# A change to a kernel

A Trainium2 kernel in raw Bass. Each change is traced through the code before it is run; then its result is given, and at the end why.

## The inputs

From the reference program:

~~~python
D_MODEL = 2048
BATCH = 1
SEQ = 256
DEPTH = 1
D_POOL = D_MODEL // 2
POOL_WINDOWS = (2, 4, 8, 16)
POOL_GROUPS = len(POOL_WINDOWS)
POOL_GW = D_POOL // POOL_GROUPS
D_HGRN = D_MODEL // 2
HGRN_HEAD_DIM = 128
HGRN_HEADS = D_HGRN // HGRN_HEAD_DIM
CHUNK = 64
D_IN = D_POOL + 4 * D_HGRN + 2 * D_MODEL
D_FF = ((8 * D_MODEL // 3 + 127) // 128) * 128
CONV_WIDTH = 3
PLE_DIM = 256
EPS = 1e-6
kernel_name = "hybrid_pool_hgrn2_gated_block"
_drawn_inputs = setup_inputs
def setup_inputs(seed: int = 0) -> dict:
    key = jax.random.key(seed)
    ks = jax.random.split(key, 24)
    f32 = jnp.float32
    def nrm(k, shape, scale):
        return jax.random.normal(k, shape, f32) * scale
    L = DEPTH
    return {
        "x": nrm(ks[0], (BATCH, SEQ, D_MODEL), 1.0),
        "p": nrm(ks[1], (DEPTH, BATCH, SEQ, PLE_DIM), 1.0),
        "ln_mix_w": 1.0 + nrm(ks[2], (L, D_MODEL), 0.02),
        "w_in": nrm(ks[3], (L, D_MODEL, D_IN), D_MODEL ** -0.5),
        "pool_mix_w": nrm(ks[4], (L, POOL_GROUPS, POOL_GW, POOL_GW), POOL_GW ** -0.5),
        "pool_scale": 1.0 + nrm(ks[5], (L, D_POOL), 0.02),
        "hgrn_lb_logits": nrm(ks[6], (DEPTH + 1, D_HGRN), 0.1),
        "hgrn_norm_w": 1.0 + nrm(ks[7], (L, D_HGRN), 0.02),
        "w_branch_a": nrm(ks[8], (L, D_POOL, D_MODEL), D_POOL ** -0.5),
        "w_branch_b": nrm(ks[9], (L, D_HGRN, D_MODEL), D_HGRN ** -0.5),
        "w_out": nrm(ks[10], (L, D_MODEL, D_MODEL), D_MODEL ** -0.5),
        "ln_ffn_w": 1.0 + nrm(ks[11], (L, D_MODEL), 0.02),
        "w_up": nrm(ks[12], (L, D_MODEL, 2 * D_FF), D_MODEL ** -0.5),
        "conv_w": nrm(ks[13], (L, CONV_WIDTH, 2 * D_FF), CONV_WIDTH ** -0.5),
        "conv_b": nrm(ks[14], (L, 2 * D_FF), 0.01),
        "w_down": nrm(ks[15], (L, D_FF, D_MODEL), D_FF ** -0.5),
        "ln_ple_w": 1.0 + nrm(ks[16], (L, D_MODEL), 0.02),
        "w_ple_gate": nrm(ks[17], (L, D_MODEL, D_MODEL), D_MODEL ** -0.5),
        "w_ple": nrm(ks[18], (L, PLE_DIM, D_MODEL), PLE_DIM ** -0.5),
        "ln_final_w": 1.0 + nrm(ks[19], (D_MODEL,), 0.02),
    }
def setup_inputs(seed=0):
    import zlib
    import numpy as np
    out = dict(_drawn_inputs(seed))
    spreads = {}
    factors = {'ln_mix_w': 3.473,
     'pool_scale': 59.1,
     'hgrn_norm_w': 78.232,
     'ln_ffn_w': 14.316,
     'conv_b': 27.988,
     'ln_ple_w': 200.0,
     'ln_final_w': 24.504,
     'w_ple_gate': 22.832,
     'p': 8.0,
     'w_ple': 8.0}
    for name, (base, spread) in spreads.items():
        noise = np.random.default_rng([zlib.crc32(name.encode()), seed]).standard_normal(out[name].shape)
        drawn = base * np.exp(spread * noise) if base else spread * noise
        out[name] = __import__('jax').numpy.asarray(drawn.astype(out[name].dtype))
    for name, factor in factors.items():
        out[name] = (out[name] * factor).astype(out[name].dtype)
    return out
~~~

## The kernel

This version passes the check below. Parts that the changes do not touch are left out, as marked.

~~~python
from contextlib import ExitStack
import concourse.bass as bass
import numpy as np
from concourse import mybir
ALU = mybir.AluOpType
ACT = mybir.ActivationFunctionType
AX_X = mybir.AxisListType.X
F32 = mybir.dt.float32
F32R = mybir.dt.float32r
I32 = mybir.dt.int32
P = 128
SEQ = 256
TB = SEQ // P
D = 2048
KD = D // P
# ... lines 16 to 25 left out
EPS = 1e-6
NCOL = 512
NQ = D // NCOL
FW = NCOL // 2
# ... lines 30 to 32 left out
RING = 4
LEAD = RING - 1
UK = KD // 2
# ... lines 36 to 38 left out
MIX = 10 * UK
# ... lines 40 to 49 left out
COL_Q, COL_F, COL_I, COL_G = (D_POOL + j * D_HGRN for j in range(4))
COL_GA = D_POOL + 4 * D_HGRN
COL_GB = COL_GA + D
PROJ = [c + NCOL * g for g in range(2) for c in (COL_Q, COL_F, COL_I, COL_G)] + [0, NCOL]
END = [UK * (c + 1) for c in range(10)]
# ... lines 55 to 71 left out
def chunk_end(c):
    if c < C_MIX:
        return END[c]
# ... lines 75 to 79 left out
        return up_slot(c - C_UP)
    if c < C_GATE:
# ... lines 82 to 89 stand in the diff
    + [(PV[g], f"pv{g}") for g in range(2)]
    + [(OBT[g], f"obT{g}") for g in range(2)]
    + [(END[8 + g] + 1 + 2 * k, f"{('band', 'mix')[k]}{g}") for g in range(2) for k in range(2)]
# ... lines 93 to 110 left out
SPLIT_TB = 3
# ... lines 112 to 116 left out
def build(nc, x, x_t, p_t, vecs, convs, w_in, pool_mix_w, w_branch_a, w_branch_b, w_out, w_up, w_down,
          w_ple_gate, w_ple, ln_final_w, ident_c, levels_c, band_c, out):
    with ExitStack() as ctx:
        def sem(name):
            return ctx.enter_context(nc.semaphore(name))
# ... lines 122 to 129 left out
        st = sb("st", [P, 4, TB])
# ... lines 131 to 134 left out
        junk = sb("junk", [P, NCOL])
        warm = sb("warm", [P, TB * 4])
        sb("fill", [P, FILL])
        x_tok = sb("x_tok", [P, TB, D])
        xT = sb("xT", [P, KD, 2, SEQ], F32R)
        xT_hi, xT_lo = xT[:, :, 0, :], xT[:, :, 1, :]
        raw = sb("raw", [P, RING, 2, NCOL])
        w_hi = sb("w_hi", [P, RING, 2, NCOL], F32R)
        w_lo = sb("w_lo", [P, RING, 2, NCOL], F32R)
        early = ExitStack()
        x_raw = sb("x_raw", [P, KD, SEQ], F32, early)
# ... lines 146 to 155 left out
        qT = sb("qT", [P, 4, SEQ], F32, hg)
# ... lines 157 to 190 left out
        lnf = sb("lnf", [P, D], F32, last)
# ... lines 192 to 195 left out
        raw_full = [sem(f"raw_full{r}") for r in range(RING)]
        hi_full = sem("hi_full")
# ... lines 198 to 205 stand in the diff
        xT_hi_ready, xT_ready = map(sem, ("xT_hi_ready", "xT_ready"))
        tok_ready = sem("tok_ready")
        qT_ready, sig_f, gate_lin, gate_f, log_f, b_ready = map(
            sem, ("qT_ready", "sig_f", "gate_lin", "gate_f", "log_f", "b_ready"))
        arg_ready, dec_ready, qk_ready = map(sem, ("arg_ready", "dec_ready", "qk_ready"))
        arg_part = sem("arg_part")
        sc_zero, sc_ready, scX_ready = map(sem, ("sc_zero", "sc_ready", "scX_ready"))
        v_ready, g_sig, g_ready = map(sem, ("v_ready", "g_sig", "g_ready"))
        o_ready, o_sq, o_sum, o_ms, o_root, o_rstd, o_gated, o_normed = map(
            sem, ("o_ready", "o_sq", "o_sum", "o_ms", "o_root", "o_rstd", "o_gated", "o_normed"))
        obT_hi_ready, obT_ready = map(sem, ("obT_hi_ready", "obT_ready"))
        dT_ready, yaT_hi_ready, yaT_ready = map(sem, ("dT_ready", "yaT_hi_ready", "yaT_ready"))
        gates_ready, gated, m_ready, mT_hi_ready, mT_ready = map(
            sem, ("gates_ready", "gated", "m_ready", "mT_hi_ready", "mT_ready"))
        x_new, sq_ready, ms_sum, ms_ready, root_ready, rstd_ready = map(
            sem, ("x_new", "sq_ready", "ms_sum", "ms_ready", "root_ready", "rstd_ready"))
        z_half, z_read, z_ready, conv0, conv1, conv2, sig_u, prod_u, act_ready, aT_hi_ready, aT_ready = map(
            sem, ("z_half", "z_read", "z_ready", "conv0", "conv1", "conv2", "sig_u", "prod_u", "act_ready", "aT_hi_ready", "aT_ready"))
        pT_hi_ready, pT_ready, sig_ready, emb_ready, y_pre = map(
            sem, ("pT_hi_ready", "pT_ready", "sig_ready", "emb_ready", "y_pre"))
# ... lines 226 to 231 left out
        w_in_v, w_a_v, w_b_v, w_out_v = map(row_tiles, (w_in, w_branch_a, w_branch_b, w_out))
        w_up_v, w_down_v, w_pg_v, w_ple_v = map(row_tiles, (w_up, w_down, w_ple_gate, w_ple))
        def aux_flat(name):
            return aux[:, AUX[name] % 2, :]
        def aux_blocks(name, n=4):
            return aux[:, AUX[name] % 2, 0:n * SEQ].rearrange("p (b t) -> p b t", t=SEQ)
        def aux_arrived(eng, name, it=None):
            eng.wait_ge(aux_ready, plus(AUX[name] + 1, 2, it))
        def chunk_done(eng, c, it=None):
            eng.wait_ge(units_done, plus(chunk_end(c), 2 * UK, it))
        def main_acc(c, tb, width=NCOL):
# ... lines 243 to 248 left out
        def cols(n):
            return slice(n * NCOL, (n + 1) * NCOL)
# ... lines 251 to 258 left out
        def _(sp):
            def slot_split(u, it=None):
                if u >= RING:
                    sp.wait_ge(lo_full, plus(u - RING + 1, 2 * UK, it))
            def rows(u, w, k, col):
                slot_split(u)
                n = min(2, w.shape[1] - k)
                sp.dma_start(raw[:, u % RING, 0:n, :], w[:, k:k + n, col:col + NCOL]).then_inc(raw_full[u % RING], 32)
            def up_unit(u, k, col, width, it=None):
                def src(c):
                    at = slice(c, c + width) if it is None else bass.ds(it * (2 * FW) + c, width)
                    return w_up_v[:, k:k + 2, at]
                slot_split(u, it)
# ... lines 272 to 293 stand in the diff
                    sp.dma_start(band[:], band_c).then_inc(late_in, 16)
                    sp.dma_start(mixw[:].rearrange("p g a n -> p (g a) n"),
                                 pool_mix_w[0].rearrange("g (a p) n -> p (g a) n", p=P)).then_inc(late_in, 16)
            u = MIX
            for n in range(NQ):
                for w, k, col in ((w_in_v, UK, COL_GA), (w_in_v, UK, COL_GB), (w_a_v, UB, 0), (w_b_v, UB, 0)):
                    for i in range(k):
                        rows(u, w, 2 * i, col + n * NCOL)
# ... lines 302 to 348 left out
        def _(pe):
            def main_released(c):
# ... lines 351 to 358 left out
                elif c < C_UP:
                    pe.wait_ge(x_new, 2 * (c - C_WOUT + 1))
                elif c < C_DOWN:
                    pe.wait_ge(z_read, c - C_UP + 2)
                elif c < C_GATE:
                    pe.wait_ge(x_new, 2 * (NQ + c - C_DOWN + 1))
                else:
                    pe.wait_ge((sig_ready, emb_ready)[(c - C_GATE) % 2], 2 * ((c - C_GATE) // 2 + 1))
# ... lines 367 to 373 stand in the diff
                elif kind == "diag":
                    pe.wait_ge(sc_ready, 8 * g + 1)
                elif kind == "prod" and name[-1] != "8":
                    pe.wait_ge(sc_ready, 8 * g + 1 + int(name[-1]))
                elif kind == "prod":
                    pe.wait_ge(scX_ready, g + 1)
                elif kind == "pv":
# ... lines 381 to 389 left out
                elif name[:3] == "x1T":
                    pe.wait_ge(xT_ready, 4 * (NQ + g + 1))
# ... lines 392 to 398 left out
            def row_tile(u, c, i, n, hi, lo, k, a, tb, width=NCOL, tiles=2):
                acc = main_acc(c, tb, width)
                th = hi[:, k + a, tb * P:(tb + 1) * P]
                tl = lo[:, k + a, tb * P:(tb + 1) * P]
                wh = w_hi[:, u % RING, a, 0:width]
                wl = w_lo[:, u % RING, a, 0:width]
                first, end = i == 0 and a == 0, i == n - 1 and a == tiles - 1
                pe.matmul(acc, th, wh, start=first, stop=False)
                pe.matmul(acc, th, wl, start=False, stop=False)
                return pe.matmul(acc, tl, wh, start=False, stop=end)
            def unit(u, c, i, n, hi, lo, k, it=None, width=NCOL, tiles=2):
                pe.wait_ge(lo_full, plus(u + 1, 2 * UK, it))
                for a in range(tiles):
                    for tb in range(TB):
                        mm = row_tile(u, c, i, n, hi, lo, k, a, tb, width, tiles)
                mm.then_inc(units_done, 1)
            def first_row_tile():
# ... lines 416 to 425 stand in the diff
                for tb in range(TB):
                    pe.matmul(main_acc(0, tb), tl[tb], wh, start=False, stop=False)
            def first_unit():
                first_row_tile()
                pe.wait_ge(xT_ready, 2)
                pe.wait_ge(lo_full, 1)
                for tb in range(TB):
                    mm = row_tile(0, 0, 0, UK, xT_hi, xT_lo, 0, 1, tb)
                mm.then_inc(units_done, 1)
            def chunk_unit(u, c, i, n, hi, lo, k, **more):
                if i == 0 and c >= 2:
                    main_released(c - 2)
                unit(u, c, i, n, hi, lo, k, **more)
                for name in AUX_AT.get(u, ()):
                    side(name)
            def up_rows(j, u, i, it=None, blocks=4):
                pe.wait_ge(lo_full, plus(u + 1, 2 * UK, it))
# ... lines 443 to 446 left out
                for a in range(2):
                    k = 2 * i + a
                    for b in range(blocks):
                        pe.matmul(up_acc(j, b), w_hi[:, u % RING, a, b * P:(b + 1) * P],
                                  xT[:, k, :, :].rearrange("p h t -> p (h t)"), start=(k == 0), stop=False)
                    for b in range(blocks):
# ... lines 453 to 458 stand in the diff
                    mm = pe.transpose(aux_flat("rB")[:, tb * P:(tb + 1) * P], rstd[:, 1, tb:tb + 1].to_broadcast([P, P]), ident[:])
                mm.then_inc(aux_ready, 1)
            def transposes(name, src, n=4):
                dst = aux_blocks(name)
                for b in range(n):
                    for tb in range(TB):
                        mm = pe.transpose(dst[:, b, tb * P:(tb + 1) * P], src(b, tb), ident[:])
                mm.then_inc(aux_ready, 1)
# ... lines 467 to 470 left out
            def score_diag(g):
# ... lines 472 to 474 left out
                for h in range(4):
                    for t in range(TB):
                        o, s = (2 * h + t) * P, slice(t * P, (t + 1) * P)
                        mm = pe.matmul(flat[:, o:o + P], kT[:, h, s], qT[:, h, s], start=True, stop=True)
                mm.then_inc(aux_ready, 1)
            def score_level(g, l):
                pe.wait_ge(qk_ready, 8 * g + l)
                flat, e = aux_flat(f"prod{g}.{l}"), dec[:, l % 2, :]
                for h in range(4):
                    for t in range(TB if l < 8 else 1):
# ... lines 485 to 490 left out
                        mm = pe.matmul(flat[:, o:o + n], e[:, a:a + P], right, start=True, stop=True)
                mm.then_inc(aux_ready, 1)
            def read_out(g):
# ... lines 494 to 497 left out
                for h in range(4):
# ... lines 499 to 502 left out
                    mm = pe.matmul(o, scT[:, 2 * h + 1, :], v_tok[:, 1, hc], start=False, stop=True)
                mm.then_inc(aux_ready, 1)
            def pool_means(g):
# ... lines 506 to 508 left out
                for b in range(4):
                    w, bc = 2 * g + b // 2, slice(b * P, (b + 1) * P)
                    pe.matmul(dst[:, b, :], tok[:, 0, bc], band[:, w, 0:2 * P], start=True, stop=False)
                    mm = pe.matmul(dst[:, b, P:2 * P], tok[:, 1, bc], band[:, w, 2 * P:3 * P], start=False, stop=True)
                mm.then_inc(aux_ready, 1)
            def pool_mix(g):
                pe.wait_ge(dT_ready, g + 1)
                dst = aux_blocks(f"mix{g}")
                for b in range(4):
                    w, o = 2 * g + b // 2, (b % 2) * P
                    for a in range(2):
                        mm = pe.matmul(dst[:, b, :], mixw[:, w, a, o:o + P], dT[:, 2 * (b // 2) + a, :],
                                       start=(a == 0), stop=(a == 1))
                mm.then_inc(aux_ready, 1)
            def side(name):
# ... lines 524 to 533 left out
                elif name[:4] == "prod":
                    score_level(int(name[4]), int(name[6]))
                elif name[:2] == "pv":
                    read_out(int(name[2]))
                elif name[:3] == "obT":
                    pe.wait_ge(o_normed, int(name[3]) + 1)
                    transposes(name, tok_block(o_heads))
                elif name[:4] == "band":
# ... lines 542 to 547 stand in the diff
                elif name[:3] == "x1T":
                    pe.wait_ge(x_new, 2 * (int(name[3]) + 1))
                    transposes(name, x_block(int(name[3])))
                elif name[:3] == "x2T":
# ... lines 552 to 556 left out
            def warm_up(n):
                for _ in range(n):
                    pe.matmul(main[:, 0, 0, 0:P], junk[:, 0:P], junk[:, 0:P], start=True, stop=True)
            pe.wait_ge(junk_set, 1)
            warm_up(11)
            u = 0
            first_unit()
            u = 1
# ... lines 565 to 572 stand in the diff
                                                  (yaT_hi, yaT_lo, UB), (obT_hi, obT_lo, UB))):
                    for i in range(nu):
                        if n == 0 and i == 0 and k >= 2:
                            pe.wait_ge((yaT_ready, obT_ready)[k - 2], 8)
                        chunk_unit(u, C_MIX + 4 * n + k, i, nu, hi, lo, 2 * i)
# ... lines 578 to 584 left out
            for i in range(UK):
                if i % 2 == 0:
                    pe.wait_ge(xT_ready, 4 * (NQ + i // 2 + 1))
# ... lines 588 to 616 left out
            for tb in range(TB):
                for j in range(SPLIT_TB):
                    pe.wait_ge(lo_full, u + j + 1)
                    for a in range(2):
                        i = UK - SPLIT_TB + j
                        mm = row_tile(u + j, c, i, UK, xT_hi, xT_lo, 2 * i, a, tb)
# ... lines 623 to 625 left out
                pe.wait_ge(lo_full, u + SPLIT_TB + 1)
                for a in range(2):
                    mm = row_tile(u + SPLIT_TB, c + 1, 0, 1, pT_hi, pT_lo, 0, a, tb)
                mm.then_inc(ple_done, 1)
        @block.scalar
        def _(ac):
            def split_hi(u, it=None):
                if u >= UNITS:
                    return
                ac.wait_ge(raw_full[u % RING], plus(32 * (u // RING + 1), 32 * (2 * UK // RING), it))
                if u >= RING:
                    ac.wait_ge(units_done, plus(u - RING + 1, 2 * UK, it))
                w = width_of(u, it)
                ac.activation(w_hi[:, u % RING, :, 0:w], raw[:, u % RING, :, 0:w], ACT.Copy).then_inc(hi_full, 1)
            def store(c, dst, norm, done, func=ACT.Copy):
                chunk_done(ac, c)
                ac.wait_ge(rstd_ready, norm + 1)
# ... lines 643 to 649 stand in the diff
                aux_arrived(ac, name)
# ... lines 651 to 661 stand in the diff
                ac.wait_ge(arg_ready, 8 * g + l)
                e = dec[:, l % 2, :]
# ... lines 664 to 667 left out
                elif l < 8:
                    ac.activation(e, e, ACT.Exp).then_inc(dec_ready, 1)
                else:
                    ev = e.rearrange("p (h c m) -> p h c m", h=4, m=CHUNK)
                    bv = bT[:].rearrange("p h (c m) -> p h c m", m=CHUNK)
                    ac.activation(ev[:, :, 0:2, :], ev[:, :, 0:2, :], ACT.Exp)
                    ac.activation(ev[:, :, 2, :], bv[:, :, 2, :], ACT.Exp)
# ... lines 675 to 685 stand in the diff
                    ac.activation(qT[:], aux_blocks(f"qT{g}"), ACT.Copy).then_inc(qT_ready, 1)
                if s == END[c + 1]:
                    aux_arrived(ac, f"qT{g}")
                    store(c + 1, lambda tb: tok[:, tb, :], 0, tok_ready)
                if s == END[c + 1] + 2:
                    aux_arrived(ac, f"fT{g}")
# ... lines 692 to 714 left out
            def pool_branch(g, s):
# ... lines 716 to 718 left out
                if s == END[8 + g] + 2:
# ... lines 720 to 722 left out
                    ac.activation(dT[:], aux_blocks(f"band{g}"), ACT.Copy).then_inc(dT_ready, 1)
            def up_post(j, i, it=None):
                nf = 2 if j else 1
                f0 = lambda f: slice(f, f + 1) if it is None else bass.ds(it * 4 + f, 1)
                if i == 0:
                    chunk_done(ac, C_UP + j, it)
                    ac.activation(z[:, 0:2 * nf, :], up_acc(j, slice(0, 2 * nf))[:, :, SEQ:NCOL], ACT.Copy).then_inc(z_half, 1)
# ... lines 730 to 739 left out
                if i == 6:
                    ac.wait_ge(act_ready, plus(j + 1, 2, it))
# ... lines 742 to 757 stand in the diff
                    if s == END[8 + g] + 4:
                        hi_blocks(f"mix{g}", yaT_hi, 4 * g, VCOL["pool_scale"] + 4 * g, yaT_hi_ready)
                    if s == OBT[g] + 1:
                        hi_blocks(f"obT{g}", obT_hi, 4 * g, VCOL["hgrn_norm"] + 4 * g, obT_hi_ready)
                for n in range(NQ):
# ... lines 763 to 768 left out
                    if s == merge_slot(n, 3) + 2:
                        aux_arrived(ac, f"mT{n}")
                        ac.activation(mT_hi[:, 4 * n:4 * n + 4, :], aux_blocks(f"mT{n}"), ACT.Copy).then_inc(mT_hi_ready, 1)
                    for norm, at, name, vec in ((1, out_slot(n), f"x1T{n}", "ln_ffn"), (2, down_slot(n), f"x2T{n}", "ln_ple")):
                        if s == at + 1:
                            ac.wait_ge(x_new, 2 * (NQ * (norm - 1) + n + 1))
# ... lines 775 to 786 left out
                if s == P_T + 1:
                    ac.wait_ge(p_in, 16)
                    ac.activation(pT_hi[:], p_raw[:], ACT.Copy).then_inc(pT_hi_ready, 1)
# ... lines 790 to 793 left out
            ac.wait_ge(vec_in, 16)
            x_hi(0)
# ... lines 796 to 803 stand in the diff
            for s in range(UP, UP + 2 * UK):
                slot(s)
            with ac.Fori(0, UP_PAIRS) as it:
                for j in (2, 3):
                    for i in range(UK):
                        split_hi(UP + j * UK + i + LEAD, it)
# ... lines 810 to 812 left out
            def end_gate(tb):
                ac.wait_ge(gate_done, tb + 1)
                if tb == 0:
                    ac.wait_ge(x_new, 2 * (3 * NQ - 1))
                ac.activation(sig_g[:, tb, :], main_acc(C_GATE + 2 * NQ - 2, tb), ACT.Sigmoid,
# ... lines 818 to 824 stand in the diff
                ac.activation(junk[:, 0:at.stop - at.start], x_tok[:, tb, at], ACT.Square,
                              accum_out=ssq_end[:, tb, b or 0:(b or 0) + 1]).then_inc(end_sq, 1)
            def end_scale(tb, at):
                ac.activation(x_tok[:, tb, at], x_tok[:, tb, at], ACT.Copy, scale=rstd[:, 3, tb:tb + 1]).then_inc(y_low, 1)
# ... lines 829 to 837 left out
            end_scale(1, cols(0))
            end_scale(1, cols(1))
        @block.vector
        def _(dve):
            def split_lo(u, it=None):
                if u >= UNITS:
                    return
                dve.wait_ge(hi_full, plus(u + 1, 2 * UK, it))
# ... lines 846 to 851 stand in the diff
                    dve.scalar_tensor_tensor(out=xT_lo[:, k, :], in0=x_raw[:, k, :], scalar=vecT[:, k:k + 1],
                                             in1=xT_hi[:, k, :].bitcast(F32), op0=ALU.mult, op1=ALU.subtract).then_inc(xT_ready, 1)
            def lo_blocks(name, lo, hi, first, vec, hi_done, done, count):
                for b in range(4):
                    dve.wait_ge(hi_done, count + 2 * (b // 2) + 2)
                    dve.scalar_tensor_tensor(out=lo[:, first + b, :], in0=aux_blocks(name)[:, b, :],
                                             scalar=vecT[:, vec + b:vec + b + 1], in1=hi[:, first + b, :].bitcast(F32),
                                             op0=ALU.mult, op1=ALU.subtract).then_inc(done, 1)
# ... lines 860 to 864 left out
            def rsqrt(ms, first, tmp, dst, done):
                step(dve.tensor_tensor(tmp, first, first, ALU.mult))
# ... lines 867 to 875 stand in the diff
                rsqrt(st[:, 1, :], st[:, 0, :], st[:, 3, :], rstd[:, norm, :], rstd_ready)
            def exponents(g, l):
                prev = f"prod{g}.{l - 2}" if l > 2 else ("obT0" if g else None)
                if prev:
                    aux_arrived(dve, prev)
                e = dec[:, l % 2, :]
                if l == 1:
                    ev, bv = halves(e, CHUNK), halves(bT_flat, CHUNK)
                    end = bv[:, :, 0, CHUNK - 1:CHUNK].to_broadcast([P, 8, CHUNK])
                    dve.tensor_tensor(ev[:, :, 0, :], end, bv[:, :, 0, :], ALU.subtract).then_inc(arg_ready, 1)
                elif l < 8:
# ... lines 887 to 890 left out
                    dve.tensor_tensor(ev[:, :, 1, :], bv[:, :, 1, :], ref, ALU.subtract).then_inc(arg_ready, 1)
# ... lines 892 to 964 left out
            def up_post(j, i, it=None):
                nf = 2 if j else 1
                f0 = lambda f: slice(f, f + 1) if it is None else bass.ds(it * 4 + f, 1)
                if i == 0:
# ... lines 969 to 972 left out
                    dve.tensor_tensor(zs, zs, rB[:].rearrange("p (b t) -> p b t", b=1).to_broadcast([P, 2 * nf, SEQ]),
                                      ALU.mult).then_inc(z_ready, 1)
# ... lines 975 to 986 left out
                if i == 4:
                    dve.wait_ge(sig_u, plus(j + 1, 2, it))
                    dve.wait_ge(prod_u, plus(j + 1, 2, it))
                    dve.tensor_tensor(act[:, 0:nf, :], act[:, 0:nf, :], act_sig[:, 0:nf, :], ALU.mult).then_inc(act_ready, 1)
                if i == 6:
                    dve.wait_ge(aT_hi_ready, plus(j + 1, 2, it))
# ... lines 993 to 1012 stand in the diff
                    if s == END[8 + g] + 4:
                        lo_blocks(f"mix{g}", yaT_lo, yaT_hi, 4 * g, VCOL["pool_scale"] + 4 * g, yaT_hi_ready, yaT_ready, 4 * g)
                    if s == OBT[g] + 1:
                        lo_blocks(f"obT{g}", obT_lo, obT_hi, 4 * g, VCOL["hgrn_norm"] + 4 * g, obT_hi_ready, obT_ready, 4 * g)
                for n in range(NQ):
                    for k, sig in ((2, sig_a), (3, sig_b)):
                        if s == merge_slot(n, k):
                            chunk_done(dve, C_MIX + 4 * n + k)
                            dve.wait_ge(gates_ready, 4 * n + 4)
                            for tb in range(TB):
                                dve.tensor_tensor(sig[:, tb, :], main_acc(C_MIX + 4 * n + k, tb), sig[:, tb, :], ALU.mult).then_inc(gated, 1)
                    if s == merge_slot(n, 3):
                        dve.wait_ge(gated, 4 * n + 4)
                        if n:
                            aux_arrived(dve, f"mT{n - 1}")
                        dve.tensor_tensor(m_tok[:], sig_a[:], sig_b[:], ALU.add).then_inc(m_ready, 1)
                    if s == merge_slot(n, 3) + 2:
                        dve.wait_ge(mT_hi_ready, n + 1)
                        dve.tensor_tensor(mT_lo[:, 4 * n:4 * n + 4, :], aux_blocks(f"mT{n}"),
                                          mT_hi[:, 4 * n:4 * n + 4, :].bitcast(F32), ALU.subtract).then_inc(mT_ready, 1)
                    for norm, c, at, name, vec in ((1, C_WOUT + n, out_slot(n), f"x1T{n}", "ln_ffn"),
                                                   (2, C_DOWN + n, down_slot(n), f"x2T{n}", "ln_ple")):
# ... lines 1035 to 1041 stand in the diff
                            mean_square(norm)
                            if norm == 2:
                                inverse_rms(norm)
                        if s == at + 2:
                            lo_blocks(name, xT_lo, xT_hi, 4 * n, VCOL[vec] + 4 * n, xT_hi_ready, xT_ready, 4 * (NQ * norm + n))
                    if s == ple_slot(n) and n < NQ - 1:
                        chunk_done(dve, C_GATE + 2 * n + 1)
                        for tb in range(TB):
                            dve.wait_ge(sig_ready, 2 * n + tb + 1)
                            dve.tensor_tensor(sig_g[:, tb, :], main_acc(C_GATE + 2 * n + 1, tb), sig_g[:, tb, :], ALU.mult).then_inc(emb_ready, 1)
                        for tb in range(TB):
                            dve.wait_ge(emb_ready, 2 * n + tb + 1)
                            dve.tensor_tensor(x_tok[:, tb, cols(n)], x_tok[:, tb, cols(n)], sig_g[:, tb, :], ALU.add).then_inc(x_new, 1)
# ... lines 1055 to 1064 stand in the diff
                if s == UP:
                    dve.wait_ge(conv_in, 16)
                if s == UP + 3:
                    inverse_rms(1)
                if s == UP + 6:
                    aux_arrived(dve, "rB")
                    dve.tensor_copy(rB[:], aux_flat("rB")[:, 0:SEQ]).then_inc(z_read, 1)
                if UP + UK <= s < UP + 2 * UK or DOWN <= s < DOWN + UK:
                    up_post((s - UP) // UK - 1, s % UK)
                if s == P_T + 1:
                    dve.wait_ge(pT_hi_ready, 1)
# ... lines 1076 to 1091 stand in the diff
                for j in (2, 3):
                    for i in range(UK):
                        split_lo(UP + j * UK + i + LEAD, it)
# ... lines 1095 to 1097 left out
            def end_embed(tb, at, count):
                sig = sig_g[:, tb, at]
                dve.tensor_tensor(sig, main[:, (C_GATE + 1) % 2, tb, at], sig, ALU.mult).then_inc(emb_ready, 1)
                dve.wait_ge(emb_ready, 2 * (NQ - 1) + count)
                xs = x_tok[:, tb, (NQ - 1) * NCOL + at.start:(NQ - 1) * NCOL + at.stop]
                dve.tensor_tensor(xs, xs, sig, ALU.add).then_inc(x_new, 1)
            def end_mean(tb, b, src, dst, count, done):
                dve.wait_ge(end_sq, count)
                dve.scalar_tensor_tensor(out=dst, in0=ssq_end[:, tb, b:b + 1], scalar=1.0 / D, in1=src,
                                         op0=ALU.mult, op1=ALU.add).then_inc(done, 1)
# ... lines 1108 to 1174 left out
def laid_out(inputs):
    v = {n: np.asarray(inputs[n]) for n in ("x", "p", "ln_mix_w", "ln_ffn_w", "ln_ple_w", "pool_scale", "hgrn_norm_w",
                                            "hgrn_lb_logits", "conv_w", "conv_b")}
    rows = [v[n].reshape(-1, P) for n in ("ln_mix_w", "ln_ffn_w", "ln_ple_w", "pool_scale", "hgrn_norm_w", "hgrn_lb_logits")]
# ... lines 1179 to 1190 left out
    return (np.eye(P, dtype=np.float32), np.stack(masks, 1).astype(np.float32),
            np.stack(bands, 1).astype(np.float32))
# ... lines 1193 to 1206 left out
~~~

## The check

Each version is built for the chip and then run in the instruction-level simulator with its race detector on. The run must end, and the outputs must be finite and agree with the reference within bounds. A version can fail by a data race, a semaphore race, a deadlock, NaN or inf, wrong values, a read of memory that it has not written, or a refusal by the build. The simulator fills memory that was never written with NaN and refuses most reads of bytes that still belong to an earlier tile. The race detector takes semaphore waits and drains, with what follows from them, as order. Queue order serves between TensorE's matmuls and transposes, except in the row-tile case below; on another engine it does not order a compute instruction's write after an earlier compute instruction's read, whatever the distance. It also counts as data races, when nothing orders them, two engines on one PSUM bank and 32-partition quadrant, reads included; two matmuls from different row tiles of one tiling mode into one bank and quadrant; and two Pool instructions in which different Q7 cores both read or both write the same 16 partitions, the cores being counted from each operand's start partition. A wait on an engine's compute instruction covers its earlier compute instructions. Most reads of SBUF or PSUM bytes last written under another tensor's name are refused, padding included.

## Change 1, to the kernel above

~~~diff
--- before.py
+++ after.py
@@ -82,8 +82,12 @@
         return down_slot(c - C_DOWN)
     return (gate_slot, ple_slot)[(c - C_GATE) % 2]((c - C_GATE) // 2)
 P_T = DOWN + 14
+X_TOK_AT = [20, 24, 28, 32]
+SQ_AT = 6
+MS_AT = SQ_AT + 4
+STORE0 = MS_AT + 3
 AUX_USES = sorted(
-    [(END[4 * g] + 2, f"qT{g}") for g in range(2)]
+    [(MS_AT, "ms"), (STORE0 + 1, "qT0"), (END[4] + 2, "qT1")]
     + [(END[4 * g + 1] + 1, f"fT{g}") for g in range(2)]
     + [(LEVEL0[g] + 1, f"diag{g}") for g in range(2)]
     + [(level_slot(g, l) + 3, f"prod{g}.{l}") for g in range(2) for l in range(1, 9)]
@@ -198,8 +202,10 @@
         lo_full = sem("lo_full")
         units_done = sem("units_done")
         aux_ready = sem("aux_ready")
-        x_in = [sem(f"x_in{i}") for i in range(4)]
-        junk_set, first_raw, first_hi, first_lo = map(sem, ("junk_set", "first_raw", "first_hi", "first_lo"))
+        x_in = [sem(f"x_in{i}") for i in range(UK)]
+        raw_half = [sem(f"raw_half{r}") for r in range(RING)]
+        junk_set, hi_half, lo_half = map(sem, ("junk_set", "hi_half", "lo_half"))
+        sq_part, sum_part = sem("sq_part"), sem("sum_part")
         const_in, vec_in, conv_in, tok_in, late_in, p_in, lnf_in, out_done = map(
             sem, ("const_in", "vec_in", "conv_in", "tok_in", "late_in", "p_in", "lnf_in", "out_done"))
         lb_ready, scan_keep_set, half_set = map(sem, ("lb_ready", "scan_keep_set", "half_set"))
@@ -272,22 +278,23 @@
                 sp.dma_start(raw[:, u % RING, :, 0:width], src(col)).then_inc(raw_full[u % RING], 16)
                 sp.dma_start(raw[:, u % RING, :, width:2 * width], src(D_FF + col)).then_inc(raw_full[u % RING], 16)
             x_v = x[0].rearrange("(b p) n -> p b n", p=P)
-            def x_piece(i, k, n):
-                sp.dma_start(x_raw[:, k:k + n, :], x_t[:, k:k + n, :]).then_inc(x_in[i], 16)
-            x_piece(0, 0, 2)
-            at = slice(PROJ[0], PROJ[0] + NCOL)
-            sp.dma_start(raw[:, 0, 0, :], w_in_v[:, 0, at]).then_inc(first_raw, 16)
-            sp.dma_start(raw[:, 0, 1, :], w_in_v[:, 1, at]).then_inc(raw_full[0], 32)
-            x_piece(1, 2, 2)
-            rows(1, w_in_v, 2, PROJ[0])
-            x_piece(2, 4, 4)
-            rows(2, w_in_v, 4, PROJ[0])
-            x_piece(3, 8, 8)
-            rows(3, w_in_v, 6, PROJ[0])
-            for u in range(4, MIX):
+            def x_piece(i):
+                sp.dma_start(x_raw[:, 2 * i:2 * i + 2, :], x_t[:, 2 * i:2 * i + 2, :]).then_inc(x_in[i], 16)
+            def half_rows(u):
+                slot_split(u)
+                at = slice(PROJ[0], PROJ[0] + NCOL)
+                sp.dma_start(raw[:, u % RING, 0, :], w_in_v[:, 2 * u, at]).then_inc(raw_half[u % RING], 16)
+                sp.dma_start(raw[:, u % RING, 1, :], w_in_v[:, 2 * u + 1, at]).then_inc(raw_full[u % RING], 32)
+            x_piece(0)
+            for u in range(UK):
+                half_rows(u)
+                if 0 < u < UK:
+                    x_piece(u)
+            for u in range(UK, MIX):
                 rows(u, w_in_v, 2 * (u % UK), PROJ[u // UK])
-                if u in (4, 5):
-                    sp.dma_start(x_tok[:, u - 4, :], x_v[:, u - 4, :]).then_inc(tok_in, 16)
+                if u in X_TOK_AT:
+                    n = X_TOK_AT.index(u)
+                    sp.dma_start(x_tok[:, :, cols(n)], x_v[:, :, cols(n)]).then_inc(tok_in, 16)
                 if u == 14:
                     sp.dma_start(convT[:], convs).then_inc(conv_in, 16)
                     sp.dma_start(levels[:], levels_c).then_inc(late_in, 16)
@@ -367,7 +374,9 @@
             def aux_released(name):
                 kind, g = name.rstrip("0123456789."), name.split(".")[0][-1:]
                 g = int(g) if g.isdigit() else 0
-                if kind == "qT":
+                if kind == "ms":
+                    pe.wait_ge(ms_ready, 1)
+                elif kind == "qT":
                     pe.wait_ge(qT_ready, g + 1)
                 elif kind == "fT":
                     pe.wait_ge(sig_f, 2 * (g + 1))
@@ -416,10 +425,10 @@
                 wh, wl = w_hi[:, 0, 0, :], w_lo[:, 0, 0, :]
                 th, tl = ([t[:, 0, tb * P:(tb + 1) * P] for tb in range(TB)] for t in (xT_hi, xT_lo))
                 pe.wait_ge(xT_hi_ready, 1)
-                pe.wait_ge(first_hi, 1)
+                pe.wait_ge(hi_half, 1)
                 for tb in range(TB):
                     pe.matmul(main_acc(0, tb), th[tb], wh, start=True, stop=False)
-                pe.wait_ge(first_lo, 1)
+                pe.wait_ge(lo_half, 1)
                 for tb in range(TB):
                     pe.matmul(main_acc(0, tb), th[tb], wl, start=False, stop=False)
                 pe.wait_ge(xT_ready, 1)
@@ -453,6 +462,11 @@
                         mm = pe.matmul(up_acc(j, b)[:, 0:SEQ], w_lo[:, u % RING, a, b * P:(b + 1) * P], xT[:, k, 0, :],
                                        start=False, stop=(k == KD - 1))
                 mm.then_inc(units_done, 1)
+            def token_sums():
+                pe.wait_ge(sum_part, 5)
+                for tb in range(TB):
+                    mm = pe.matmul(aux_flat("ms")[:, tb:tb + 1], x_raw[:, 0, tb * P:(tb + 1) * P], junk[:, 0:1], start=True, stop=True)
+                mm.then_inc(aux_ready, 1)
             def rstd_rows():
                 pe.wait_ge(rstd_ready, 2)
                 for tb in range(TB):
@@ -542,6 +556,8 @@
                     pool_means(int(name[4]))
                 elif name[:3] == "mix":
                     pool_mix(int(name[3]))
+                elif name == "ms":
+                    token_sums()
                 elif name[:2] == "mT":
                     pe.wait_ge(m_ready, int(name[2]) + 1)
                     transposes(name, tok_block(m_tok))
@@ -565,8 +581,17 @@
             for c in range(C_MIX):
                 for i in range(c == 0, UK):
                     if c == 0:
-                        pe.wait_ge(xT_ready, 2 * (i + 1))
-                    chunk_unit(u, c, i, UK, xT_hi, xT_lo, 2 * i)
+                        pe.wait_ge(xT_ready, 2 * i + 1)
+                        pe.wait_ge(lo_half, i + 1)
+                        for tb in range(TB):
+                            row_tile(u, c, i, UK, xT_hi, xT_lo, 2 * i, 0, tb)
+                        pe.wait_ge(xT_ready, 2 * i + 2)
+                        pe.wait_ge(lo_full, i + 1)
+                        for tb in range(TB):
+                            mm = row_tile(u, c, i, UK, xT_hi, xT_lo, 2 * i, 1, tb)
+                        mm.then_inc(units_done, 1)
+                    else:
+                        chunk_unit(u, c, i, UK, xT_hi, xT_lo, 2 * i)
                     u += 1
             for n in range(NQ):
                 for k, (hi, lo, nu) in enumerate(((xT_hi, xT_lo, UK), (xT_hi, xT_lo, UK),
@@ -643,7 +668,7 @@
                 for tb in range(TB):
                     ac.activation(dst(tb), main_acc(c, tb), func, scale=rstd[:, norm, tb:tb + 1]).then_inc(done, 1)
             def x_hi(i):
-                ac.wait_ge(x_in[(0, 1, 2, 2, 3, 3, 3, 3)[i]], 16)
+                ac.wait_ge(x_in[i], 16)
                 for k in (2 * i, 2 * i + 1):
                     ac.activation(xT_hi[:, k, :], x_raw[:, k, :], ACT.Copy, scale=vecT[:, k:k + 1]).then_inc(xT_hi_ready, 1)
             def hi_blocks(name, dst, first, vec, done):
@@ -651,11 +676,20 @@
                 for b in range(4):
                     ac.activation(dst[:, first + b, :], aux_blocks(name)[:, b, :], ACT.Copy,
                                   scale=vecT[:, vec + b:vec + b + 1]).then_inc(done, 1)
+            def half_hi(u):
+                ac.wait_ge(raw_half[u % RING], 16 * (u // RING + 1))
+                if u >= RING:
+                    ac.wait_ge(units_done, u - RING + 1)
+                ac.activation(w_hi[:, u % RING, 0, :], raw[:, u % RING, 0, :], ACT.Copy).then_inc(hi_half, 1)
+                ac.wait_ge(raw_full[u % RING], 32 * (u // RING + 1))
+                ac.activation(w_hi[:, u % RING, 1, :], raw[:, u % RING, 1, :], ACT.Copy).then_inc(hi_full, 1)
+            def square_rows(q):
+                ac.wait_ge(xT_ready, 4 * (q + 1))
+                ac.activation(x_raw[:, 4 * q:4 * q + 4, :], x_raw[:, 4 * q:4 * q + 4, :], ACT.Square).then_inc(sq_part, 1)
             def squares(norm, n):
-                ac.wait_ge(tok_in, 16 * TB)
                 for tb in range(TB):
-                    if norm or n or tb:
-                        ac.wait_ge(sq_ready, TB * (NQ * norm + n) + tb)
+                    if norm > 1 or n or tb:
+                        ac.wait_ge(sq_ready, TB * (NQ * (norm - 1) + n) + tb)
                     ac.activation(junk[:], x_tok[:, tb, cols(n)], ACT.Square,
                                   accum_out=ssq[:, norm, tb, n:n + 1]).then_inc(sq_ready, 1)
             def decay(g, l):
@@ -675,11 +709,11 @@
                     ac.activation(ev[:, :, 3, :], ev[:, :, 3, :], ACT.Exp).then_inc(dec_ready, 1)
             def hgrn(g, s):
                 c = 4 * g
-                if s == END[c]:
+                if s == (STORE0, END[4])[g]:
                     if g:
                         aux_arrived(ac, "fT0")
                     store(c, lambda tb: tok[:, tb, :], 0, tok_ready)
-                if s == END[c] + 3:
+                if s == (STORE0 + 2, END[4] + 3)[g]:
                     aux_arrived(ac, f"qT{g}")
                     if g:
                         ac.wait_ge(qk_ready, 8)
@@ -742,16 +776,16 @@
                     k = slice(up_tile(j), up_tile(j) + nf) if it is None else bass.ds(it * 4 + up_tile(j), nf)
                     ac.activation(aT_hi[:, k, :], act[:, 0:nf, :], ACT.Copy).then_inc(aT_hi_ready, 1)
             def slot(s):
-                if s == 0:
-                    x_hi(LEAD)
-                split_hi(s + LEAD)
-                if 0 < s < UK - LEAD:
+                if s < UK - LEAD:
+                    half_hi(s + LEAD)
                     x_hi(s + LEAD)
+                else:
+                    split_hi(s + LEAD)
                 if s == 9:
                     ac.wait_ge(lb_ready, 1)
                     ac.activation(lbT[:, 0, :], lbT[:, 1, :], ACT.Sigmoid).then_inc(lb_ready, 1)
-                if 4 <= s < 4 + NQ:
-                    squares(0, s - 4)
+                if SQ_AT <= s < SQ_AT + 4:
+                    square_rows(s - SQ_AT)
                 for g in range(2):
                     hgrn(g, s)
                     pool_branch(g, s)
@@ -796,8 +830,8 @@
             ac.wait_ge(raw_full[0], 32)
             ac.activation(w_hi[:, 0, 1, :], raw[:, 0, 1, :], ACT.Copy).then_inc(hi_full, 1)
             for u in range(1, LEAD):
+                half_hi(u)
                 x_hi(u)
-                split_hi(u)
             for s in range(UP):
                 slot(s)
             ac.wait_ge(conv_in, 16)
@@ -818,7 +852,7 @@
                               scale=rstd[:, 2, tb:tb + 1]).then_inc(sig_ready, 1)
             def end_square(tb, b, count):
                 ac.wait_ge(x_new, 2 * (3 * NQ - 1) + count)
-                ac.wait_ge(sq_ready, TB * (4 * NQ - 1))
+                ac.wait_ge(sq_ready, TB * (3 * NQ - 1))
                 if count > 1:
                     ac.wait_ge(end_sq, count - 1)
                 at = slice((NQ - 1) * NCOL, D) if b is None else slice((NQ - 1) * NCOL + b * FW, (NQ - 1) * NCOL + (b + 1) * FW)
@@ -846,6 +880,22 @@
                 w = width_of(u, it)
                 dve.tensor_tensor(w_lo[:, u % RING, :, 0:w], raw[:, u % RING, :, 0:w], w_hi[:, u % RING, :, 0:w].bitcast(F32),
                                   ALU.subtract).then_inc(lo_full, 1)
+            def half_lo(u):
+                dve.wait_ge(hi_half, u + 1)
+                dve.tensor_tensor(w_lo[:, u % RING, 0, :], raw[:, u % RING, 0, :], w_hi[:, u % RING, 0, :].bitcast(F32),
+                                  ALU.subtract).then_inc(lo_half, 1)
+                dve.wait_ge(hi_full, u + 1)
+                dve.tensor_tensor(w_lo[:, u % RING, 1, :], raw[:, u % RING, 1, :], w_hi[:, u % RING, 1, :].bitcast(F32),
+                                  ALU.subtract).then_inc(lo_full, 1)
+            def sum_rows(q):
+                dve.wait_ge(sq_part, q + 1)
+                if q > 1:
+                    dve.wait_ge(sum_part, q - 1)
+                dve.tensor_tensor(x_raw[:, 0:4, :], x_raw[:, 0:4, :], x_raw[:, 4 * q:4 * q + 4, :], ALU.add).then_inc(sum_part, 1)
+                if q == 3:
+                    for n in (2, 1):
+                        dve.wait_ge(sum_part, 5 - n)
+                        dve.tensor_tensor(x_raw[:, 0:n, :], x_raw[:, 0:n, :], x_raw[:, n:2 * n, :], ALU.add).then_inc(sum_part, 1)
             def x_lo(i):
                 for k in (2 * i, 2 * i + 1):
                     dve.wait_ge(xT_hi_ready, k + 1)
@@ -867,9 +917,9 @@
                 step(dve.scalar_tensor_tensor(out=tmp, in0=tmp, scalar=-0.5, in1=ms, op0=ALU.mult, op1=ALU.mult))
                 dve.scalar_tensor_tensor(out=dst, in0=tmp, scalar=1.5, in1=first, op0=ALU.add, op1=ALU.mult).then_inc(done, 1)
             def mean_square(norm):
-                dve.wait_ge(sq_ready, TB * NQ * (norm + 1))
+                dve.wait_ge(sq_ready, TB * NQ * norm)
                 dve.reduce_sum(st[:, 2, :], ssq[:, norm], AX_X).then_inc(ms_sum, 1)
-                dve.wait_ge(ms_sum, norm + 1)
+                dve.wait_ge(ms_sum, norm)
                 dve.tensor_scalar(st[:, 1, :], st[:, 2, :], 1.0 / D, EPS, ALU.mult, ALU.add).then_inc(ms_ready, 1)
             def inverse_rms(norm):
                 dve.wait_ge(root_ready, norm + 1)
@@ -993,20 +1043,23 @@
                     k = slice(up_tile(j), up_tile(j) + nf) if it is None else bass.ds(it * 4 + up_tile(j), nf)
                     dve.tensor_tensor(aT_lo[:, k, :], act[:, 0:nf, :], aT_hi[:, k, :].bitcast(F32), ALU.subtract).then_inc(aT_ready, 1)
             def slot(s):
-                if s == 0:
-                    x_lo(LEAD)
-                split_lo(s + LEAD)
-                if 0 < s < UK - LEAD:
+                if s < UK - LEAD:
+                    half_lo(s + LEAD)
                     x_lo(s + LEAD)
+                else:
+                    split_lo(s + LEAD)
+                if SQ_AT < s < SQ_AT + 4:
+                    sum_rows(s - SQ_AT)
                 if s == 7:
                     lbc = VCOL["lb"]
                     dve.tensor_tensor(lbT[:, 1, :], vecT[:, lbc:lbc + 8], vecT[:, lbc + 8:lbc + 16], ALU.subtract).then_inc(lb_ready, 1)
                 if s == 10:
                     dve.wait_ge(lb_ready, 2)
                     dve.tensor_scalar(lbT[:, 1, :], lbT[:, 0, :], -1.0, 1.0, ALU.mult, ALU.add).then_inc(lb_ready, 1)
-                if s == UK - 1:
-                    mean_square(0)
-                if s == UK:
+                if s == MS_AT + 1:
+                    aux_arrived(dve, "ms")
+                    dve.tensor_scalar(st[:, 1, :], aux_flat("ms")[:, 0:TB], 1.0 / D, EPS, ALU.mult, ALU.add).then_inc(ms_ready, 1)
+                if s == MS_AT + 2:
                     inverse_rms(0)
                 for g in range(2):
                     hgrn(g, s)
@@ -1035,7 +1088,7 @@
                         if s == at:
                             chunk_done(dve, c)
                             if norm == 1 and n == 0:
-                                dve.wait_ge(sq_ready, TB * NQ)
+                                dve.wait_ge(tok_in, 16 * NQ)
                             for tb in range(TB):
                                 dve.tensor_tensor(x_tok[:, tb, cols(n)], main_acc(c, tb), x_tok[:, tb, cols(n)], ALU.add).then_inc(x_new, 1)
                         if s == at + 1 and n == NQ - 1:
@@ -1055,10 +1108,10 @@
                     if s == ple_slot(n) + 2 and n < NQ - 1:
                         dve.wait_ge(lnf_in, 16)
                         for tb in range(TB):
-                            dve.wait_ge(sq_ready, TB * (3 * NQ + n) + tb + 1)
+                            dve.wait_ge(sq_ready, TB * (2 * NQ + n) + tb + 1)
                             dve.tensor_tensor(x_tok[:, tb, cols(n)], x_tok[:, tb, cols(n)], lnf[:, cols(n)], ALU.mult).then_inc(y_pre, 1)
                     if s == ple_slot(n) + 3 and n == NQ - 2:
-                        dve.wait_ge(sq_ready, TB * (4 * NQ - 1))
+                        dve.wait_ge(sq_ready, TB * (3 * NQ - 1))
                         dve.reduce_sum(base[:, 0, :], ssq[:, 3, :, 0:NQ - 1], AX_X).then_inc(base_sum, 1)
                         dve.wait_ge(base_sum, 1)
                         dve.tensor_scalar(base[:, 1, :], base[:, 0, :], 1.0 / D, EPS, ALU.mult, ALU.add).then_inc(base_ready, 1)
@@ -1076,16 +1129,16 @@
                     dve.tensor_tensor(pT_lo[:], p_raw[:], pT_hi[:].bitcast(F32), ALU.subtract).then_inc(pT_ready, 1)
             dve.memset(junk[:, 0:P], 1.0).then_inc(junk_set, 1)
             dve.wait_ge(vec_in, 16)
-            dve.wait_ge(first_raw, 16)
-            dve.tensor_copy(w_hi[:, 0, 0, :], raw[:, 0, 0, :]).then_inc(first_hi, 1)
-            dve.wait_ge(first_hi, 1)
-            dve.tensor_tensor(w_lo[:, 0, 0, :], raw[:, 0, 0, :], w_hi[:, 0, 0, :].bitcast(F32), ALU.subtract).then_inc(first_lo, 1)
+            dve.wait_ge(raw_half[0], 16)
+            dve.tensor_copy(w_hi[:, 0, 0, :], raw[:, 0, 0, :]).then_inc(hi_half, 1)
+            dve.wait_ge(hi_half, 1)
+            dve.tensor_tensor(w_lo[:, 0, 0, :], raw[:, 0, 0, :], w_hi[:, 0, 0, :].bitcast(F32), ALU.subtract).then_inc(lo_half, 1)
             x_lo(0)
             dve.wait_ge(hi_full, 1)
             dve.tensor_tensor(w_lo[:, 0, 1, :], raw[:, 0, 1, :], w_hi[:, 0, 1, :].bitcast(F32), ALU.subtract).then_inc(lo_full, 1)
             for u in range(1, LEAD):
+                half_lo(u)
                 x_lo(u)
-                split_lo(u)
             for s in range(UP + 2 * UK):
                 slot(s)
             with dve.Fori(0, UP_PAIRS) as it:
~~~

### Trace

1. The diff, hunk by hunk.
   - Constants and `AUX_USES`: an "ms" use at slot 10, qT0 moved to slot 14.
   - Semaphores: eight `x_in`; `raw_half[4]`, `hi_half`, `lo_half`, `sq_part`, `sum_part`; `first_*` removed.
   - SP: `x_piece` in eight pairs of rows, `half_rows` for units 0..7, x_tok as four column DMAs on `tok_in`.
   - PE: `aux_released("ms")`, renamed waits in `first_row_tile`, `token_sums`, chunk 0 in halves.
   - ACT: `x_hi`, `half_hi`, `square_rows`, `squares` renumbered, hgrn slots, slot body, preamble.
   - DVE: `half_lo`, `sum_rows`, `mean_square` renumbered, slot body, waits on `tok_in` and `sq_ready`, preamble.

2. Aux order. MS_AT = 10 and STORE0 = 13, so ms is at 10, qT0 at 14 and fT0 at END[1]+1 = 17. The bank follows `AUX[name] % 2`, and counts follow the index, so inserting one use and removing none shifts them consistently. `aux_released("ms")` waits on `ms_ready` 1, given by the DVE instruction that reads the bank. That closes the release of the ms bank.

3. Raw DMAs. Unit u takes row 2u with `raw_half[u % 4]` += 16 and row 2u+1 with `raw_full[u % 4]` += 32. Unit 0: 16 and 32. Unit 4: 32 and 64. Unit 7: slot 3, 32 and 64. `half_hi` waits 16*(u//4+1) and 32*(u//4+1), which match. Unit 8 uses `rows` and `split_hi`, waiting `raw_full[0]` 96, consistent with 32 per earlier unit. Does unit 4 overwrite raw slot 0 early? `slot_split(4)` waits `lo_full` 1, and DVE's second half follows its first, so the wait covers both. Closed.

4. x pieces. Piece i raises `x_in[i]`, one semaphore per DMA; `x_hi(i)` waits 16 on it. Eight pieces for i = 0..7; the preamble does 0..2 and slots 0..4 do 3..7. Closed.

5. `square_rows(q)` for q = 0..3 at slots 6..9 waits `xT_ready` 4, 8, 12, 16, so the `x_lo` reads of those rows are complete before the in-place square. `sum_rows` runs at slots 7, 8, 9 with q = 1, 2, 3; q = 2 waits `sum_part` 1, q = 3 waits 2. Then n = 2 waits 3 and n = 1 waits 4, giving five increments. `token_sums` waits 5, reads `x_raw[:, 0]` against `junk[:, 0:1]`, memset to 1.0 before any matmul. Each output is one fp32 column with two columns in one bank; `start=True` on the second clears bits, not data, and neither accumulates. The result is squared sums per token, times 1/D plus EPS. Values close.

6. Could anything reuse x_raw before `token_sums` reads it? The printed qT write is at slot 15, behind a store waiting on `rstd_ready` 1, which descends from the ms read. The overlays of x_raw are in left-out lines. The instruction that raises `root_ready` is also left out, so whether its place still suits an ms at slot 11 cannot be settled from the print.

7. x_tok. Four DMAs at units 20, 24, 28, 32 raise `tok_in` to 64; DVE waits `16 * NQ` = 64, the full total, so sharing the semaphore is harmless. ACT's `squares` lost its `tok_in` wait, but norm 1 squares come after `x_new`. Renumbering: norm 1, n = 0, tb = 0 waits nothing; norm 1 ends at 8, and `mean_square(1)` waits TB*NQ*1 = 8 with `ms_sum` 1. The end total before the last block is 2*(12-1) = 22, as both waits say. Closed.

8. Chunk 0 on PE. Trip i = 1 waits `xT_ready` 3, `lo_half` 2, then `xT_ready` 4, `lo_full` 2. Trip 7 waits 15, 8, 16, 8. `lo_half` is raised only by DVE, in order: unit 0 in the preamble, 1 and 2 there, 3..7 in slots. The wait on DVE's w_lo covers w_hi, which DVE read. Good for i ≥ 1.

9. Who raises `hi_half`? Unit 0 is raised by DVE: `dve.tensor_copy(w_hi[:, 0, 0, :], raw[:, 0, 0, :]).then_inc(hi_half, 1)`. Units 1..7 are raised by ACT: `ac.activation(w_hi[:, u % RING, 0, :], ...).then_inc(hi_half, 1)`. The old `first_hi` had one producer. Question: is ACT's first increment ordered after DVE's?
   - ACT path: `vec_in`, `x_hi(0)` on `x_in[0]`, `raw_full[0]` 32, copy of row 1, then `half_hi(1)`: `raw_half[1]` 16, no `units_done` wait as u < RING, activation, increment.
   - DVE path: memset, `vec_in`, `raw_half[0]` 16, copy, increment.
   No ACT wait names anything DVE raises. The DMA waits order only the data: `half_rows(1)` has no `slot_split` wait since 1 < RING. The first back-pressure is `half_hi(4)`, on `units_done` 1. So ACT may raise `hi_half` for units 1, 2 and 3 while DVE's copy is unfinished.

10. Who waits at value 1? PE: `pe.wait_ge(hi_half, 1)` then a matmul with `wh = w_hi[:, 0, 0, :]`. DVE: `dve.wait_ge(hi_half, 1)` then the subtract reading the same row. Either can be met by ACT's increment for unit 1, which says nothing of DVE's copy. The Trainium skill's big-picture page states that engines run in parallel and synchronise only through semaphores; its VectorE page adds that a same-engine read after write needs a semaphore, so DVE queue order does not rescue the second wait. Does a left-out line close it? ACT's left-out preamble lines cannot wait on the new name, and DVE's copy raises nothing else. Nothing printed orders the two producers.

11. `half_lo(1)` waits `hi_half` 2, likewise a mixture: one DVE and one ACT increment, or ACT's units 1 and 2. `hi_full`, by contrast, is raised by ACT alone for every unit, so it is sound.

12. Weighing. The count and value checks close. The place of the `root_ready` producer is unseen and carries a smaller chance of a hang. The printed fault is `hi_half` with two unordered producers and waits at 1 that either can meet. It arises in the first instructions whatever timing the run takes; the unordered read of `w_hi[:, 0, 0, :]` is its consequence. The forecast is a semaphore race.

Verdict before the run: it fails with a semaphore race (chance of passing: 7 in 100).

### Result

The version failed with a semaphore race.

~~~text
SemaphoreRace: Activation (I-6417) increments semaphore 121:hi_half from 1 to 2 and is not ordered after DVE (I-8078)'s wait for it >= 1, which can be met by DVE (I-8076) (incremented it to 1) and also by this update: on hardware the wait may pass after either.
~~~

## Trying a fix

Steps 9 and 10 found this: I-8076 is DVE's copy of unit 0, I-8078 its subtract behind `wait_ge(hi_half, 1)`, and I-6417 an ACT `half_hi` activation taking the count from 1 to 2. Unit 0 needs its own semaphore, leaving `hi_half` to ACT alone.

~~~diff
--- before.py
+++ after.py
@@ -205,5 +205,5 @@
         x_in = [sem(f"x_in{i}") for i in range(UK)]
         raw_half = [sem(f"raw_half{r}") for r in range(RING)]
-        junk_set, hi_half, lo_half = map(sem, ("junk_set", "hi_half", "lo_half"))
+        junk_set, first_hi, hi_half, lo_half = map(sem, ("junk_set", "first_hi", "hi_half", "lo_half"))
         sq_part, sum_part = sem("sq_part"), sem("sum_part")
         const_in, vec_in, conv_in, tok_in, late_in, p_in, lnf_in, out_done = map(
@@ -426,5 +426,5 @@
                 th, tl = ([t[:, 0, tb * P:(tb + 1) * P] for tb in range(TB)] for t in (xT_hi, xT_lo))
                 pe.wait_ge(xT_hi_ready, 1)
-                pe.wait_ge(hi_half, 1)
+                pe.wait_ge(first_hi, 1)
                 for tb in range(TB):
                     pe.matmul(main_acc(0, tb), th[tb], wh, start=True, stop=False)
@@ -882,5 +882,5 @@
                                   ALU.subtract).then_inc(lo_full, 1)
             def half_lo(u):
-                dve.wait_ge(hi_half, u + 1)
+                dve.wait_ge(hi_half, u)
                 dve.tensor_tensor(w_lo[:, u % RING, 0, :], raw[:, u % RING, 0, :], w_hi[:, u % RING, 0, :].bitcast(F32),
                                   ALU.subtract).then_inc(lo_half, 1)
@@ -1131,6 +1131,6 @@
             dve.wait_ge(vec_in, 16)
             dve.wait_ge(raw_half[0], 16)
-            dve.tensor_copy(w_hi[:, 0, 0, :], raw[:, 0, 0, :]).then_inc(hi_half, 1)
-            dve.wait_ge(hi_half, 1)
+            dve.tensor_copy(w_hi[:, 0, 0, :], raw[:, 0, 0, :]).then_inc(first_hi, 1)
+            dve.wait_ge(first_hi, 1)
             dve.tensor_tensor(w_lo[:, 0, 0, :], raw[:, 0, 0, :], w_hi[:, 0, 0, :].bitcast(F32), ALU.subtract).then_inc(lo_half, 1)
             x_lo(0)
~~~

`first_hi` is raised only by DVE's copy, and `hi_half` only by ACT for units 1 to 7, so `half_lo(u)` waits for count u. `lo_half` keeps its single producer and its counts. One semaphore more is a small risk. The larger one is the unseen producer of `root_ready`: if ACT still takes the mean square at its old slot, it blocks before the splits that slot 11 needs, and the run deadlocks. Chance of passing: 72 in 100.

The patched version passed the check.

The run confirms that the patched version passes, though it was not run on a chip. The patch cures the fault: `first_hi` is raised by DVE alone and `hi_half` by ACT alone, and it gives up no overlap and no part of the change, at the cost of one semaphore. The forecast's deadlock through `root_ready` rested on left-out lines and did not occur. PE's moved wait was not tested alone.

## Why change 1 failed

Where a wait can be met by an increment that it did not count in place of one that it counted, as here, that increment is safe only when it is ordered after the wait, or after the increments that the wait counted. ACT's increment for unit 1 is ordered after neither. The rule agrees with the message's closing words. In the kernel before change 1 the protection was `first_hi`, which DVE's copy alone raised.

A chip could be harmed (not run): if ACT's increment comes first, PE or DVE may read `w_hi[:, 0, 0, :]` before the copy lands; the Trainium skill's VectorE page shows a same-engine read after write without a semaphore reading stale data.

The trace in hindsight. Steps 9 and 10 decided it, and the message names the pair step 10 put second, DVE's own wait; PE's `pe.wait_ge(hi_half, 1)` is not the one reported. Step 11 is right: `half_lo(1)` waited 2, which a mixture of increments could meet.

One statement is wrong, in step 9: "The first back-pressure is `half_hi(4)`, on `units_done` 1". There `raw_half[0]` 32 is waited first, and the DMA that supplies it stands behind `slot_split(4)`, on `lo_full` 1. Units 1, 2 and 3 stay unordered either way.

Step 6 rested on left-out lines, and the doubt over `root_ready` and reuse of x_raw is settled for the simulator: the patched version keeps those lines and passes.

To carry over. When a change makes one semaphore count work that two engines perform, check that no wait can be met by the second engine's increment in place of the first's. Where the first item has a different producer from the rest, recount every wait on that semaphore.
